# A change to a kernel

A Trainium2 kernel in raw Bass. Each change is traced through the code before it is run; then its result is given, and at the end why.

## The inputs

From the reference program:

~~~python
D_MODEL = 1024
BATCH = 1
SEQ = 256
DEPTH = 1
EPS = 1e-6
CONV_WIDTH = D_MODEL
CONV_K = 3
GDN_HEADS = 8
GDN_DK = 128
GDN_DV = 128
GDN_CONV_K = 4
GDN_CHUNK = 64
GDN_QK = GDN_HEADS * GDN_DK
GDN_VW = GDN_HEADS * GDN_DV
D_FF = 256 * ((8 * D_MODEL // 3 + 255) // 256)
FFN_CONV_K = 3
IN_SPLITS = (CONV_WIDTH, CONV_WIDTH, CONV_WIDTH, GDN_QK, GDN_QK, GDN_VW, GDN_VW, GDN_HEADS, GDN_HEADS, D_MODEL, D_MODEL)
IN_WIDTH = sum(IN_SPLITS)
N_HEADS_A = 8
HEAD_DIM_A = 64
ROPE_DIM_A = HEAD_DIM_A // 4
NOPE_DIM_A = HEAD_DIM_A - ROPE_DIM_A
KV_RANK = 128
IDX_HEADS = 8
IDX_DIM = 32
IDX_ROPE_DIM = IDX_DIM // 4
TOPK_MAX = 256
N_HEADS_B = 8
HEAD_DIM_B = 64
WIDTH_A = N_HEADS_A * HEAD_DIM_A
WIDTH_B = N_HEADS_B * HEAD_DIM_B
MIX_WIDTH = WIDTH_A + WIDTH_B
Q_BLOCK = 128
ROPE_THETA = 500000.0
PEER_HEADS = 8
N_KEYS = 128
N_EXPERTS = N_KEYS * N_KEYS
PEER_KEY_DIM = 128
PEER_TOPK = 16
PEER_CHUNK = 128
IN_COLS = sum(IN_SIZES)
_drawn_inputs = setup_inputs
def setup_inputs(seed=0):
    out = dict(first_inputs(seed))
    for name, value in second_inputs(seed + 1).items():
        if name != "x":
            out[name + "_2"] = value
    return out
def setup_inputs(seed=0):
    import zlib
    import numpy as np
    out = dict(_drawn_inputs(seed))
    spreads = {}
    factors = {'gdn_norm_g': 5.913,
     'norm_ffn_g': 3.335,
     'g_mix_2': 2.732,
     'g_kv_2': 7.882,
     'g_out_a_2': 8.0,
     'g_out_b_2': 8.0,
     'g_ffn_2': 5.813}
    for name, (base, spread) in spreads.items():
        noise = np.random.default_rng([zlib.crc32(name.encode()), seed]).standard_normal(out[name].shape)
        drawn = base * np.exp(spread * noise) if base else spread * noise
        out[name] = jnp.asarray(drawn.astype(out[name].dtype))
    for name, factor in factors.items():
        out[name] = (out[name] * factor).astype(out[name].dtype)
    return out
~~~

## The kernel

This version passes the check below. Parts that the changes do not touch are left out, as marked.

~~~python
from contextlib import ExitStack
import numpy as np
import concourse.bass as bass
from concourse import mybir
F32 = mybir.dt.float32
U32 = mybir.dt.uint32
I32 = mybir.dt.int32
ALU = mybir.AluOpType
ACT = mybir.ActivationFunctionType
AX = mybir.AxisListType
P = 128
S = 256
NT = S // P
D = 1024
KT = D // P
# ... lines 16 to 19 left out
TAKE, PK = 64, 16
# ... lines 21 to 24 left out
FT = FF // P
BANK = 512
LEVELS = 7
BLK = 16
LEVEL0 = 4
BIG = 1e30
C_ID, C_ONE = 0, P
# ... lines 32 to 83 left out
NS = 3
UPS = FT // 2
INPUTS = """x norm_mix_g w_in conv_a_w gdn_conv_w gdn_A_log gdn_dt_bias gdn_norm_g w_a_out w_b_out w_o norm_ffn_g
w_up ffn_conv_w w_down norm_final_g c_2 positions_2 w_ada_2 b_ada_2 g_mix_2 w_in_2 g_kv_2 w_uk_2 w_uv_2 b_forget_2
g_out_a_2 g_out_b_2 w_out_2 g_ffn_2 w_peer_q_2 peer_keys1_2 peer_keys2_2 peer_u_2 peer_v_2 g_final_2""".split()
SEMAPHORES = """const_in const_rest vec_first vec_in rt0_done row_in eps_done vt_ready vt_done rt_done xn_done tr_done hTa hTd pair_ready silu_done
ab_ready ab_dve ab_act gates_done gt_ready gt_done sq_done sum_ready sqrt_done qk_done rows_out rows_in row_done qd_done
dexp_done eg_done tok_ready tok_done kk_ready kk_done pick_done blk_done sub_ready sub_used xt_done xx_ready loff_done lq_ready lq_used ld_ready x_done u_ready u_done w_ready
w_done s1_ready s1_done ws_ready vn_done o_ready o_done osq_done osum_ready osqrt_done y_done mix_done wo_ready x1_done
# ... lines 93 to 96 left out
wuk_zero diag_done pe_used half_done x_final final_done h2_done""".split()
class Chain:
    def __init__(self, eng, sem):
        self.eng, self.sem, self.n = eng, sem, 0
    def __call__(self, ins):
        ins.then_inc(self.sem, 1)
# ... lines 103 to 109 stand in the diff
def att_tick(step):
    return 36 + 4 * step
def att_heads(pr):
# ... lines 113 to 119 stand in the diff
    turns = [len(range(b, PAIR0, 4)) for b in range(4)]
    table, wide, at = {}, 4, PAIR0
    for name in names:
        if name == "|":
            wide = 2
            continue
        b = at % 4 if wide == 4 else len(table) % 2
        table[name] = (at, b, turns[b])
        turns[b] += 1
        at += 1
    return table
PAIR = pair_table()
# ... lines 132 to 140 stand in the diff
def behind(n):
    return min(max(n - lag(n), 0), SETS)
def gather_order():
    order, v = [], 0
    for n in range(SETS):
        while v < behind(n):
# ... lines 147 to 151 left out
PLACE = {who: g for g, who in enumerate(ORDER)}
# ... lines 153 to 161 left out
        turn, before = held.get(i, (0, None))
# ... lines 163 to 166 left out
def weight_blocks(A):
    w_in = A["w_in"][0].rearrange("(k p) n -> p k n", p=P)
    at = {"bg": 0, "cg": 1024, "xv": 2048, "q": 3072, "k": 4096, "v": 5120, "z": 6144, "ga": 7184, "gb": 8208}
    out = []
    count = {}
    def add(name, src, k, n, signal, by):
        count[signal] = count.get(signal, 0) + by
        out.append((name, src, k, n, signal, count[signal]))
    def inp(name, half):
        c = at[name] + half * BANK
# ... lines 177 to 179 left out
    add("ab", w_in[:, :, 7168:7184], KT, 16, "ab_ready", 1)
    inp("z", 0), inp("z", 1)
    for half in range(2):
# ... lines 183 to 185 left out
        inp(name, 0), inp(name, 1)
    for name, w in (("wa", "w_a_out"), ("wb", "w_b_out"), ("wo", "w_o")):
        for half in range(2):
            src = A[w][0].rearrange("(k p) n -> p k n", p=P)[:, :, half * BANK:(half + 1) * BANK]
            add(name, src, KT, BANK, *(("wo_ready", 3 if half == 0 else 1) if name == "wo" else ("pair_ready", 2)))
# ... lines 191 to 198 stand in the diff
    add("down", down[:, FT - 2:FT, :], 2, D, "down_ready", 0)
    w2 = A["w_in_2"][0].rearrange("(k p) n -> p k n", p=P)
    def until(name, src, n, signal, count):
        out.append((name, src, KT, n, signal, count))
    until("tok", w2[:, :, 512:952], 440, "pair_ready", PAIR["tok0"][0] + 1)
# ... lines 204 to 207 left out
    for name, w in (("wout", "w_out_2"), ("wpq", "w_peer_q_2")):
        for half in range(2):
# ... lines 210 to 222 left out
PIECE = {"tok": 0, "qb": 2, "kb": 4, "qa": 6, "vb": 8, "wout": 10, "wpq": 14}
PIECE_DONE = [("piece_used", 1)] + [("pair_ready", PAIR[n][0] + 1) for n in ("tok1", "qb1a", "qb1b", "kb1a", "kb1b")] + [
# ... lines 225 to 227 left out
def program(nc, A, out):
    ctx = ExitStack()
    with ctx:
# ... lines 231 to 237 left out
        xn = sb("xn", [P, NT, D])
        hT = sb("hT", [P, KT, S])
# ... lines 240 to 249 left out
        psum = ctx.enter_context(nc.psum_tensor("psum", [P, 8 * BANK], F32))
        bank = [psum[:, i * BANK:(i + 1) * BANK] for i in range(8)]
        h2 = [psum[:, 4 * BANK:6 * BANK], psum[:, 2 * BANK:4 * BANK]]
        ident = cst[:, C_ID:C_ID + P]
# ... lines 254 to 315 left out
        qpT = region(78, H * P).rearrange("p (h c) -> p h c", h=H)
        scr = [region(82, 2 * H * P).rearrange("p (f h c) -> p f h c", f=2, h=H),
               region(0, 2 * H * P).rearrange("p (f h c) -> p f h c", f=2, h=H)]
        gffn, gfin, keys = region(82, D), region(82, D), region(86, P)
        keysT = sb("keysT", [P, P])
# ... lines 321 to 343 left out
        bank_free = [sem(f"bank_free{i}") for i in range(4)]
        blocks = weight_blocks(A)
        landed = [16 * sum(2 if b[0] in ("up", "ab") else 1 for b in blocks[i % NS:i + 1:NS]) for i in range(len(blocks))]
        def slot(i):
            k, n = blocks[i][2:4]
            return wr[i % NS][:, 0:k * n].rearrange("p (k n) -> p k n", k=k)
        ab = wr[6 % NS][:, 0:KT * (32 + H)].rearrange("p (k n) -> p k n", k=KT)
# ... lines 351 to 361 left out
        def emptied(eng, name):
            _, b, turn = PAIR[name]
            eng.wait_ge(bank_free[b], turn + 1)
        def empties(name):
            return bank_free[PAIR[name][1]]
        def vcol(name, i):
            c = VEC[name][0] + i
            return vec[:, c:c + 1]
        block = ctx.enter_context(nc.Block())
        @block.sync
        def _(sp):
# ... lines 373 to 388 left out
            for i, (name, src, k, cols, _, _) in enumerate(blocks):
# ... lines 390 to 396 left out
                if name == "ab":
                    for g in range(2):
                        sp.dma_start(ab[:, :, 32 * g:32 * g + H], src[:, :, g * H:(g + 1) * H]).then_inc(w_in[i % NS], 16)
# ... lines 400 to 403 left out
                else:
                    sp.dma_start(slot(i), src).then_inc(w_in[i % NS], 16)
# ... lines 406 to 420 left out
                if name == "tok":
# ... lines 422 to 425 left out
                    sp.wait_ge(s["pair_ready"], MOD0 + 9)
# ... lines 427 to 435 left out
            for j in range(2, len(pieces)):
                signal, count = PIECE_DONE[j - 2]
                sp.wait_ge(s[signal], count)
# ... lines 439 to 449 left out
        def _(pe):
            pairs = [0]
            def weights(i):
                pe.wait_ge(w_in[i % NS], landed[i])
            def wide(i, act):
                weights(i)
                for half in range(2):
                    p = pairs[0]
                    if p >= 4:
                        pe.wait_ge(bank_free[p % 4], p // 4)
                    for f in range(2):
                        for k in range(KT):
                            c = (2 * half + f) * P
                            mm = nc.tensor.matmul(bank[p % 4][:, f * S:(f + 1) * S], slot(i)[:, k, c:c + P],
                                                  act[:, k, :], start=k == 0, stop=k == KT - 1)
                    mm.then_inc(s["pair_ready"], 1)
                    pairs[0] += 1
            def claim():
                p = pairs[0]
                if p >= 4:
                    pe.wait_ge(bank_free[p % 4], p // 4)
                pairs[0] += 1
                return p
            def modulation():
                for r in range(8):
                    p = claim()
                    c = 2 * D + r * BANK
                    nc.tensor.matmul(bank[p % 4][:, :], ones, acc[:, c:c + BANK], start=True,
                                     stop=True).then_inc(s["pair_ready"], 1)
                p = claim()
                for f in range(2 * KT):
# ... lines 481 to 495 stand in the diff
            for t in range(NT):
                pe.wait_ge(s["xn_done"], t + 1)
                for b in range(4):
                    for j in range(2):
                        k = 2 * b + j
                        mm = nc.tensor.transpose(bank[4 + b][:, (2 * j + t) * P:(2 * j + t + 1) * P], xn[:, t, k * P:(k + 1) * P], ident)
                    if t == NT - 1:
                        mm.then_inc(s["tr_done"], 1)
            pe.wait_ge(s["vt_done"], 1)
            pe.wait_ge(s["hTa"], 4)
            pe.wait_ge(s["hTd"], 4)
            wide(0, hT)
# ... lines 508 to 513 left out
            for i in range(1, 6):
                wide(i, hT)
            weights(6)
            pe.wait_ge(s["vt_done"], 2)
            for k in range(KT):
                mm = nc.tensor.matmul(bank[4][0:32 + H, 0:S], ab[:, k, :], hT[:, k, :], start=k == 0, stop=k == KT - 1)
            mm.then_inc(s["ab_ready"], 1)
            wide(7, hT)
# ... lines 522 to 587 left out
            for b in range(4):
                pe.wait_ge(bank_free[b], 9)
# ... lines 590 to 641 left out
            wide(19, ya)
            wide(20, ya)
            pe.wait_ge(s["y_done"], 4)
            wide(21, oT)
            wide(22, oT)
            pe.wait_ge(s["mix_done"], 4)
            for t in range(NT):
                for n in range(2):
                    weights(23 + n)
                    for k in range(KT):
# ... lines 652 to 662 stand in the diff
                    if step != m - 1:
                        weights(i)
                    pe.wait_ge(s["act_done"], step + 1)
                    for t in range(NT):
                        for r in range(2):
                            f = 2 * step + r
                            for n in range(2):
                                row = 2 * (step % 2) + r
                                mm = nc.tensor.matmul(bank[4 + 2 * n + t][:, :], act_ffn[:, f, t * P:(t + 1) * P],
                                                      slot(i)[:, row, n * BANK:(n + 1) * BANK],
# ... lines 673 to 677 left out
                if m == UPS - 2:
                    pe.wait_ge(s["ada_used"], 12)
                    modulation()
            for t in range(NT):
                for step in range(UPS - 3, UPS):
                    if t == 0 and step != UPS - 2:
                        weights(i + (step == UPS - 1))
                    pe.wait_ge(s["act_done"], step + 1)
                    for r in range(2):
                        f = 2 * step + r
                        row = 2 * (step % 2) + r
                        for n in range(2):
                            mm = nc.tensor.matmul(bank[4 + 2 * n + t][:, :], act_ffn[:, f, t * P:(t + 1) * P],
                                                  slot(i + (step == UPS - 1))[:, row, n * BANK:(n + 1) * BANK],
# ... lines 692 to 695 left out
            at = {"tok": i, "qb": i + 1, "kb": i + 2, "qa": i + 3, "vb": i + 4, "wout": i + 5, "wpq": i + 7}
            assert i + 9 == len(blocks)
            tiles_of = [slice(t * P, (t + 1) * P) for t in range(NT)]
            def claim_bank(name):
                place, b, turn = PAIR[name]
                assert place == pairs[0], name
                pairs[0] += 1
                pe.wait_ge(bank_free[b], turn)
                return bank[b]
# ... lines 705 to 707 left out
            def turn(name, t, k0, rows_done):
                pe.wait_ge(s["xn_done"], rows_done)
# ... lines 710 to 779 left out
                nc.tensor.matmul(o[:, :], latT, wuv, start=True, stop=True).then_inc(s["pair_ready"], 1)
# ... lines 781 to 809 left out
            def mixed(t, unit):
                br, pr = unit < 4, unit % 4
                if unit == 0:
# ... lines 813 to 815 left out
                    else:
                        for b in (2, 3):
                            pe.wait_ge(bank_free[b], max(v[2] for v in PAIR.values() if v[1] == b) + 1)
# ... lines 819 to 828 left out
            def peer_queries(t, j):
                o = claim_bank(f"pq{t}{j}")
                if t == 0:
                    weights(at["wpq"] + j // 2)
                    w = slot(at["wpq"] + j // 2)[:, :, (j % 2) * 2 * P:(j % 2 + 1) * 2 * P]
                else:
                    w = landed_piece(PIECE["wpq"] + j)
                for f in range(2):
                    for k in range(KT):
                        mm = nc.tensor.matmul(o[:, f * P:(f + 1) * P], w[:, k, f * P:(f + 1) * P], hT[:, k, tiles_of[t]],
                                              start=k == 0, stop=k == KT - 1)
                mm.then_inc(s["pair_ready"], 1)
            def key_scores(t, j):
                emptied(pe, f"pq{t}{j}")
                for half in range(2):
                    o = claim_bank(f"ks{t}{j}{'ab'[half]}")
                    r = slice(64 * half, 64 * half + 64)
                    for f in range(2):
                        mm = nc.tensor.matmul(o[:, f * P:(f + 1) * P], qpT[r, 2 * j + f, :], keysT[r, :], start=True, stop=True)
                    mm.then_inc(s["pair_ready"], 1)
# ... lines 849 to 876 left out
            nc.tensor.transpose(o[:, 0:P], keys, ident).then_inc(s["pair_ready"], 1)
# ... lines 878 to 908 left out
            turn("h1a", 1, 0, 6)
            turn("h1b", 1, 4, 6)
# ... lines 911 to 914 left out
            turn("mb0", 0, 4, 7)
            mixed(0, 7)
            emptied(pe, "mb0")
            for n in range(2):
                weights(at["wout"] + n)
                for k in range(4, KT):
                    nc.tensor.matmul(bank[6 + n][:, :], hT[:, k, tiles_of[0]], slot(at["wout"] + n)[:, k, :], start=k == 4, stop=False)
            turn("ma0", 0, 0, 8)
            emptied(pe, "ma0")
            for n in range(2):
                for k in range(4):
                    mm = nc.tensor.matmul(bank[6 + n][:, :], hT[:, k, tiles_of[0]], slot(at["wout"] + n)[:, k, :], start=False, stop=k == 3)
                mm.then_inc(s["wout_ready"], 1)
            emptied(pe, "h1a")
            emptied(pe, "h1b")
            by_token(1, "tok", 220)
            turn("g0a", 0, 0, 9)
# ... lines 932 to 940 stand in the diff
                key_scores(0, j)
            index_rows(1)
            by_feature(1, "qb", 0)
            by_feature(1, "qb", 1)
            index_scores(1, 0)
            index_scores(1, 1)
# ... lines 947 to 995 left out
        def _(act):
            chain = Chain(act, s["act_chain"])
            A_ = nc.scalar.activation
            def first_stats():
                A_(stat[:, 4:5], eps[:, 0:1], ACT.Sqrt)
                for t in range(NT):
# ... lines 1002 to 1004 left out
                    A_(stat[:, 4 + t:5 + t], stat[:, t:t + 1], ACT.Sqrt, scale=1.0 / D, bias=eps[:, 0:1]).then_inc(s["rt_done" if t else "rt0_done"], 1)
            def tile_stats(t, ready, each=2):
# ... lines 1007 to 1009 left out
                A_(stat[:, 4 + t:5 + t], stat[:, t:t + 1], ACT.Sqrt, scale=1.0 / D, bias=eps[:, 0:1]).then_inc(s["rt_done"], 1)
            def norm_evac(n, scale, bias=None):
                for b in range(2):
                    act.wait_ge(s["tr_done"], 4 * n + b + 1)
                    for f in range(2):
                        k = 2 * b + f
                        src = bank[4 + b][:, f * S:(f + 1) * S]
                        if bias is None:
                            A_(hT[:, k, :], src, ACT.Copy, scale=scale(k)).then_inc(s["hTa"], 1)
                        else:
                            A_(hT[:, k, :], src, ACT.Identity, scale=scale(k), bias=bias(k)).then_inc(s["hTa"], 1)
# ... lines 1021 to 1024 left out
            for p in range(12):
                act.wait_ge(bank_free[p % 4], p // 4 + 1)
# ... lines 1027 to 1032 left out
            def evac(p, dst, f, func):
                A_(dst[:, f:f + 2, :], pair(p), func).then_inc(bank_free[p % 4], 1)
# ... lines 1035 to 1066 left out
            for p in range(28, 36):
                evac(p, sga if p < 32 else sgb, 2 * ((p - 28) % 4), ACT.Sigmoid)
                if p == 29:
                    for g in range(4):
                        act.wait_ge(s["xx_ready"], g + 1)
                        A_(X[:, 4 * g:4 * g + 4, :], bank[4 + g][:, :], ACT.Copy).then_inc(s["x_done"], 1)
            for lv in range(LEVELS - LEVEL0):
                for g in range(4):
                    act.wait_ge(s["lq_ready"], 4 * lv + g + 1)
                    A_(Qs[:, 4 * g:4 * g + 4, :], bank[4 + g][:, :], ACT.Copy).then_inc(s["lq_used"], 1)
            for g in range(4):
                act.wait_ge(s["u_ready"], g + 1)
                A_(u[:, 4 * g:4 * g + 4, :], bank[4 + g][:, :], ACT.Copy).then_inc(s["u_done"], 1)
            for g in range(2):
                act.wait_ge(s["w_ready"], g + 1)
                A_(wT[:, 4 * g:4 * g + 4, :], bank[g][:, :], ACT.Copy).then_inc(s["w_done"], 1)
            for g in range(2):
                act.wait_ge(s["s1_ready"], g + 1)
                A_(S1[:, 4 * g:4 * g + 4, :], bank[2 + g][:, :], ACT.Copy).then_inc(s["s1_done"], 1)
            for n in range(4):
# ... lines 1087 to 1089 left out
                A_(oT[:, 4 * g:4 * g + 4, t * P:(t + 1) * P], src, ACT.Copy).then_inc(s["o_done"], 1)
                A_(sq.rearrange("p (h s) -> p h s", h=H)[:, 4 * g:4 * g + 4, t * P:(t + 1) * P], src,
                   ACT.Square).then_inc(s["osq_done"], 1)
            for b in range(4):
                act.wait_ge(s["osum_ready"], b + 1)
                A_(rn[:, b * BANK:(b + 1) * BANK], bank[4 + b][:, :], ACT.Sqrt, scale=1.0 / P,
# ... lines 1096 to 1102 stand in the diff
                    for r in range(8):
                        src = bank[(MOD0 + r) % 4][:, :]
                        act.wait_ge(s["pair_ready"], MOD0 + r + 1)
                        A_(modb[:, r // 2, (r % 2) * BANK:(r % 2 + 1) * BANK], src, ACT.Copy).then_inc(bank_free[(MOD0 + r) % 4], 1)
                act.wait_ge(bank_free[up_pair(m, 0) % 4], up_pair(m, 0) // 4 + 1)
                if m >= 2:
                    act.wait_ge(s["act_done"], m - 1)
                A_(sg[:, m % 2, :, :], raw2[:, (2 * m) % 4, :, :], ACT.Silu).then_inc(s["up_silu"], 1)
            def turn_evac(name, t, scale, bias=None):
                act.wait_ge(s["pair_ready"], filled(name))
                for k in range(4):
                    src = bank_of(name)[:, k * P:(k + 1) * P]
                    dst = hT[:, (4 if name == f"mb{t}" else 0) + k, t * P:(t + 1) * P]
                    if bias is None:
                        ins = A_(dst, src, ACT.Copy, scale=scale(k))
                    else:
                        ins = A_(dst, src, ACT.Identity, scale=scale(k), bias=bias(k))
                    if k == 3:
                        ins.then_inc(empties(name), 1)
            def copy_bank(name, dst, cols, scale=1.0, func=ACT.Copy, first=0, free=True):
                act.wait_ge(s["pair_ready"], filled(name))
                src = bank_of(name)[:, first:first + cols]
                if len(dst.shape) == 3:
                    src = src.rearrange("p (a c) -> p a c", a=dst.shape[1])
                elif len(dst.shape) == 4:
                    src = src.rearrange("p (a b c) -> p a b c", a=dst.shape[1], b=dst.shape[2])
                ins = A_(dst, src, func, scale=scale)
                if free:
                    ins.then_inc(empties(name), 1)
            def mod_scale(k):
                return modc[:, 1, k:k + 1]
            def mod_shift(k):
                return modc[:, 0, k:k + 1]
            def latent_stats(t):
# ... lines 1137 to 1139 left out
                A_(stat[:, 10 + t:11 + t], stat[:, 8 + t:9 + t], ACT.Sqrt, scale=1.0 / P, bias=eps[:, 0:1]).then_inc(s["lat_rt"], 1)
# ... lines 1141 to 1154 left out
            def exps(t, unit):
                br, pr = int(unit < 4), unit % 4
                emptied(act, f"lg{t}{unit}")
                for f, h in enumerate(att_heads(pr)):
# ... lines 1159 to 1161 left out
                    A_(part, part, ACT.Exp, scale=-1.0, bias=amax[:, m:m + 1], accum_out=ssum[:, c:c + 1]).then_inc(s["exp_done"], 1)
            def copy_turned(t, unit):
# ... lines 1164 to 1167 left out
                A_(pTs[t][:, unit % ring, :], bank_of(f"pT{t}{unit}")[:, 0:2 * (t + 1) * P], ACT.Copy).then_inc(empties(f"pT{t}{unit}"), 1)
            def branch_stats(t, br):
                c = 2 * t + 1 - br
                act.wait_ge(s["orow_done"], c + 1)
                chain(A_(rls[0].rearrange("p r u s -> p (r u s)")[:, 0:BANK], xn[:, t, br * BANK:(br + 1) * BANK], ACT.Square,
                         accum_out=stat[:, 16 + c:17 + c]))
                chain.wait()
                A_(stat[:, 20 + c:21 + c], stat[:, 16 + c:17 + c], ACT.Sqrt, scale=1.0 / BANK, bias=eps[:, 0:1]).then_inc(s["oss_done"], 1)
            def copy_rows(t):
                act.wait_ge(s["xn_done"], 10 + 4 * t)
                A_(h2[t], xn[:, t, :], ACT.Copy).then_inc(s["h2_done"], 1)
            def copy_peer(t, j):
                copy_bank(f"pq{t}{j}", qpT[:, 2 * j:2 * j + 2, :], 2 * P)
            def copy_scores(t, j):
                for half in range(2):
                    copy_bank(f"ks{t}{j}{'ab'[half]}", scr[t][:, half, 2 * j:2 * j + 2, :], 2 * P)
            def soften(head):
                t, h = divmod(head, H)
                mine = gsoft[:, t, h * PK:(h + 1) * PK]
                act.wait_ge(s["best_done"], head + 1)
                A_(mine, mine, ACT.Exp).then_inc(s["soft_done"], 1)
            def activate(head):
                t, h = divmod(head, H)
                cols = slice(h * PK, (h + 1) * PK)
                act.wait_ge(s["dot_done"], (head + 1) * PK)
                A_(wgt[:, t, cols], dots[:, t, cols], ACT.Gelu).then_inc(s["gelu_done"], 1)
            laid, ticks = [0], [0]
            def until(tick):
                while ticks[0] < tick:
                    m = ticks[0]
                    ticks[0] += 1
                    head = m // PK - 1
# ... lines 1200 to 1203 left out
                    while laid[0] < behind(m - 2):
# ... lines 1205 to 1214 left out
                        A_(diag[:, PE_AT[n] % DIAGS, :], ident, ACT.Copy, scale=wgt[:, t, c:c + 1]).then_inc(s["diag_done"], 1)
            tile_stats(0, "x2_done")
            tile_stats(0, "fin_done", 1)
            turn_evac("h0a", 0, mod_scale, mod_shift)
            tile_stats(1, "x2_done")
            tile_stats(1, "fin_done", 1)
            copy_bank("tok0", tokp, 440)
# ... lines 1222 to 1226 left out
            for j in range(4):
                copy_bank(f"sc0{'abcd'[j]}", rls[0][:, j, :, :], 2 * P, scale=IDX ** -0.5, func=ACT.Relu)
# ... lines 1229 to 1232 left out
            copy_bank("qa0", qtok, BANK, scale=0.125)
            copy_turned(0, 0)
            exps(0, 2)
            copy_bank("kn0", ka[:, :, 0:P], BANK)
            copy_bank("va0", va[:, 0, :], BANK)
            copy_turned(0, 1)
            exps(0, 3)
            copy_turned(0, 2)
            copy_bank("qr0", qa, BANK)
            copy_turned(0, 3)
            copy_bank("vb0", vb[:, 0, :], BANK)
# ... lines 1244 to 1256 stand in the diff
            copy_bank("tok1", tokp, 440)
# ... lines 1258 to 1265 stand in the diff
            soften(0)
            copy_index(1)
            copy_q(1, 0)
            copy_q(1, 1)
            forget(1)
            def copy_relu(j):
                if j >= 2:
                    act.wait_ge(s["score_used"], 4 + j - 1)
                copy_bank(f"sc1{'abcd'[j]}", rls[1][:, j % 2, :, :], 2 * S, scale=IDX ** -0.5, func=ACT.Relu)
# ... lines 1275 to 1283 left out
            copy_bank("qa1", qtok, BANK, scale=0.125)
            copy_bank("kn1", ka[:, :, P:S], BANK)
            copy_bank("va1", va[:, 1, :], BANK)
            until(36)
            copy_bank("vb1", vb[:, 1, :], BANK)
            for step in range(UNITS + 1):
                until(att_tick(step) + 1)
                if step == 1:
                    copy_bank("qr1", qa, BANK)
# ... lines 1293 to 1322 left out
            A_(stat[:, 5:6], amax[:, 2:3], ACT.Sqrt, scale=1.0 / D, bias=amax[:, 3:4]).then_inc(s["rt_done"], 1)
        @block.vector
        def _(dve):
            chain = Chain(dve, s["dve_chain"])
            V = nc.vector
            def first_rows():
                for t in range(NT):
# ... lines 1330 to 1332 left out
                    V.tensor_scalar(xn[:, t, :], x[:, t, :], stat[:, 6 + t:7 + t], None, ALU.mult).then_inc(s["xn_done"], 1)
            def norm_evac(n, scale, bias=None):
                for b in range(2, 4):
                    dve.wait_ge(s["tr_done"], 4 * n + b + 1)
                    for f in range(2):
                        k = 2 * b + f
                        V.tensor_scalar(hT[:, k, :], bank[4 + b][:, f * S:(f + 1) * S], scale(k),
                                        bias(k) if bias else None, ALU.mult,
                                        ALU.add if bias else ALU.bypass).then_inc(s["hTd"], 1)
            def conv(dst, src, taps, name, f0, tiles, done):
                for j in range(taps - 1, -1, -1):
# ... lines 1344 to 1346 left out
                    for n in range(2):
                        w = vcol(name, j * tiles + f0[n])
                        if back == 0:
                            ins = V.tensor_scalar(dst[:, n, :], src[:, n, :], w, None, ALU.mult)
                        else:
                            ins = V.scalar_tensor_tensor(out=dst[:, n, back:S], in0=src[:, n, 0:S - back], scalar=w,
                                                         in1=dst[:, n, back:S], op0=ALU.mult, op1=ALU.add)
                        if back == taps - 1 and n == 1 and done is not None:
                            ins.then_inc(done, 1)
# ... lines 1356 to 1387 left out
            first, last = slice(0, 12), slice(12, 24)
# ... lines 1389 to 1417 left out
            for t in range(NT):
                ins = V.tensor_tensor_scan(small[:, 6, t * P:(t + 1) * P], ones[0:H, :], small[:, 5, t * P:(t + 1) * P],
                                           0.0, ALU.mult, ALU.add)
                if t == NT - 1:
                    ins.then_inc(s["gates_done"], 1)
# ... lines 1423 to 1434 left out
            def convolved(p, half):
                for i in range(2):
                    src = pair(p + i)
                    part = ya[:, 4 * half + 2 * i:4 * half + 2 * i + 2, :]
                    dve.wait_ge(bank_free[(p + i - 2) % 4], (p + i - 2) // 4 + 1)
                    chain.wait()
                    V.tensor_tensor(t1, src, part, ALU.mult).then_inc(bank_free[(p + i) % 4], 1)
                    dve.wait_ge(bank_free[(p + i) % 4], (p + i) // 4 + 1)
                    f = 4 * half + 2 * i
                    conv(part, t1, 3, "conv_a_w", (f, f + 1), 8, None)
            def gated_by(p, half):
                chain.wait()
                for i in range(2):
                    src = pair(p + 2 + i)
                    part = ya[:, 4 * half + 2 * i:4 * half + 2 * i + 2, :]
                    V.tensor_tensor(part, src, part, ALU.mult).then_inc(bank_free[(p + 2 + i) % 4], 1)
# ... lines 1451 to 1453 left out
            for b in range(4):
                for f in range(2):
                    for t in range(NT):
                        ins = V.tensor_scalar(DT[:, t * H + 2 * b + f, :], rows[:, 2 * b + f, 0, t * P:(t + 1) * P],
                                              Gtok[:, t, 2 * b + f:2 * b + f + 1], 0.0, ALU.subtract, ALU.min)
                        if f == 1 and t == NT - 1:
                            ins.then_inc(s["row_done"], 1)
# ... lines 1461 to 1463 left out
            for b in range(4):
                dve.wait_ge(s["dexp_done"], b + 1)
                for t in range(NT):
                    c = slice(t * H + 2 * b, t * H + 2 * b + 2)
                    ins = V.tensor_tensor(LT[:, c, :], DT[:, c, :],
                                          rows[:, 2 * b:2 * b + 2, 1, t * P:(t + 1) * P], ALU.mult)
                    if t == NT - 1:
                        ins.then_inc(s["row_done"], 1)
# ... lines 1472 to 1487 left out
            def substitute(rows):
                for r in rows:
# ... lines 1490 to 1492 left out
                    ins = V.tensor_tensor(Ytmp[:, :, rest], row, Y[:, :, r:r + 1].to_broadcast([P, NT * H, BLK - 1 - r]), ALU.mult)
                    chain(ins)
                    chain.wait()
                    ins = V.tensor_tensor(Y[:, :, rest], Y[:, :, rest], Ytmp[:, :, rest], ALU.subtract)
                    if r % 2 or r == BLK - 2:
                        ins.then_inc(s["sub_used"], 1)
# ... lines 1499 to 1522 left out
            for n in range(8):
# ... lines 1524 to 1527 left out
                if n < 4:
                    scale, dst = Gtok[:, t, H + h0:H + h0 + 4], Vb[:, 4 * g:4 * g + 4, :]
                elif t == 0:
                    scale, dst = DT[:, h0:h0 + 4, P - 1], Kd[:, h0:h0 + 4, :]
                else:
                    scale, dst = kbs[:, h0:h0 + 4], Kb[:, h0:h0 + 4, :]
                V.tensor_tensor(dst, src, scale.unsqueeze(2).to_broadcast([P, 4, P]), ALU.mult).then_inc(s["tok_done"], 1)
# ... lines 1535 to 1557 left out
            for b in range(4):
                dve.wait_ge(s["osqrt_done"], b + 1)
                c = slice(b * BANK, (b + 1) * BANK)
                chain(V.reciprocal(rn[:, c], rn[:, c]))
                chain.wait()
                chain(V.scalar_tensor_tensor(out=rn[:, c], in0=rn[:, c], scalar=vcol("gdn_norm_g", 0), in1=zflat[:, c],
# ... lines 1564 to 1566 left out
            for p in range(36, 40):
                part = sga[:, 2 * (p - 36):2 * (p - 36) + 2, :]
                V.tensor_tensor(part, pair(p), part, ALU.mult).then_inc(bank_free[p % 4], 1)
            for p in range(40, 44):
                c = slice(2 * (p - 40), 2 * (p - 40) + 2)
                V.tensor_tensor(sgb[:, c, :], pair(p), sgb[:, c, :], ALU.mult).then_inc(bank_free[p % 4], 1)
                dve.wait_ge(bank_free[p % 4], p // 4 + 1)
# ... lines 1574 to 1576 left out
                chain(V.reciprocal(stat[:, 6 + t:7 + t], stat[:, 4 + t:5 + t]))
                chain.wait()
            def add_to_x(t, ready, count, done):
                for n in range(2):
                    dve.wait_ge(s[ready], count(n))
                    c = slice(n * BANK, (n + 1) * BANK)
# ... lines 1583 to 1593 stand in the diff
                    src = pair(p)
                    if m >= 2:
                        dve.wait_ge(s["act_done"], m - 1)
                    conv(raw2[:, (2 * m + g) % 4, :, :], src, 3, "ffn_conv_w", (g * FT + 2 * m, g * FT + 2 * m + 1), 2 * FT,
                         bank_free[p % 4])
                for j in ADA_AT.get(m, ()):
# ... lines 1600 to 1603 left out
                    for k in range(KT):
                        ins = V.scalar_tensor_tensor(out=part, in0=ada[j % 2][:, k, :], scalar=csil[:, k:k + 1], in1=part,
                                                     op0=ALU.mult, op1=ALU.add)
                        if k == KT - 1:
                            ins.then_inc(s["ada_used"], 1)
                        else:
                            chain(ins)
                            chain.wait()
                if m == UPS - 2:
                    dve.wait_ge(s["pair_ready"], MOD0 + 9)
                    src = bank[(MOD0 + 8) % 4]
                    chain(V.tensor_copy(modc[:, 0, :], src[:, 0:KT]))
                    c = VEC["g_mix_2"][0]
                    V.scalar_tensor_tensor(out=modc[:, 1, :], in0=src[:, KT:2 * KT], scalar=1.0, in1=vec[:, c:c + KT],
                                           op0=ALU.add, op1=ALU.mult).then_inc(bank_free[(MOD0 + 8) % 4], 1)
            def finish_block(t):
# ... lines 1620 to 1628 left out
                V.tensor_scalar(xn[:, t, :], x[:, t, :], stat[:, 6 + t:7 + t], None, ALU.mult).then_inc(s["xn_done"], 1)
            def turn_evac(name, t):
                dve.wait_ge(s["pair_ready"], filled(name))
                for k in range(4, KT):
                    ins = V.tensor_scalar(hT[:, k, t * P:(t + 1) * P], bank_of(name)[:, (k - 4) * P:(k - 3) * P],
                                          modc[:, 1, k:k + 1], modc[:, 0, k:k + 1], ALU.mult, ALU.add)
                    if k == KT - 1:
                        ins.then_inc(empties(name), 1)
# ... lines 1637 to 1682 left out
            def index_sum(t, j):
# ... lines 1684 to 1686 left out
                for b in range(2):
                    src = rls[t][:, j % (4, 2)[t], b, :]
                    w = iws[:, t, 4 * b + j:4 * b + j + 1]
                    if j == 0 and b == 0:
                        ins = V.tensor_scalar(part, src, w, None, ALU.mult)
                    else:
                        ins = V.scalar_tensor_tensor(out=part, in0=src, scalar=w, in1=part, op0=ALU.mult, op1=ALU.add)
                    if b:
                        ins.then_inc(s["score_used"], 1)
# ... lines 1696 to 1716 left out
            def mask_logits(t, unit):
# ... lines 1718 to 1721 left out
                for f in range(2):
                    m = 2 * (UNITS * t + unit) + f
                    ins = V.tensor_tensor_reduce(lgs[t][:, unit % ring, f, :], bank_of(name)[:, f * n:(f + 1) * n],
                                                 neg[t] if unit < 4 else negA[:, 0:n], -1.0, -FAR, ALU.add, ALU.min, amax[:, m:m + 1])
                    if f:
                        ins.then_inc(empties(name), 1)
# ... lines 1728 to 1738 left out
            def branch_norm(t, br):
                c = 2 * t + 1 - br
                dve.wait_ge(s["oss_done"], c + 1)
                dve.wait_ge(s["orow_done"], c + 1)
                chain(V.reciprocal(stat[:, 24 + c:25 + c], stat[:, 20 + c:21 + c]))
                chain.wait()
                part = xn[:, t, br * BANK:(br + 1) * BANK]
                V.tensor_scalar(part, part, stat[:, 24 + c:25 + c], None, ALU.mult).then_inc(s["xn_done"], 1)
# ... lines 1747 to 1751 left out
            def gated_add(t, ready, counts, gate, done, banks):
                for n in range(2):
                    c = slice(n * BANK, (n + 1) * BANK)
# ... lines 1755 to 1758 left out
            def peer_rows(t):
                dve.wait_ge(s["x3_done"], 2 * t + 2)
                inverse_root(t, 8 + t)
                for n in range(2):
                    c = slice(n * BANK, (n + 1) * BANK)
                    chain(V.scalar_tensor_tensor(out=xn[:, t, c], in0=x[:, t, c], scalar=stat[:, 6 + t:7 + t],
                                                 in1=modb[:, 2, c], op0=ALU.mult, op1=ALU.mult))
                    chain.wait()
                    V.tensor_tensor(xn[:, t, c], xn[:, t, c], modb[:, 1, c], ALU.add).then_inc(s["xn_done"], 1)
            def peer_evac(t):
                name = f"g{t}b"
                dve.wait_ge(s["pair_ready"], filled(name))
                V.tensor_copy(hT[:, 4:8, t * P:(t + 1) * P],
                              bank_of(name)[:, :].rearrange("p (k c) -> p k c", k=4)).then_inc(empties(name), 1)
            def route(head, step):
                t, h = divmod(head, H)
                cols = slice(h * PK, (h + 1) * PK)
                halves = range(2)
                first, second = slice(0, 8), slice(8, PK)
                sums = cand[:, 0, :]
                flat = [hot[:, half * S:(half + 1) * S].rearrange("p (j a) -> p j a", a=PK) for half in halves]
# ... lines 1780 to 1787 stand in the diff
                if step == 1:
                    chain.wait()
                    for half in halves:
                        chain(V.max_index(topi[:, half, first], top[:, half, first], scores(half)))
                if step == 2:
                    chain.wait()
                    for half in halves:
                        chain(V.match_replace(scores(half), top[:, half, first], scores(half), FAR))
# ... lines 1796 to 1805 left out
                if step == 5:
                    chain.wait()
                    chain(V.tensor_copy(topf[:, 0:2, :], topi[:, 0:2, :]))
                    chain(V.max(best[:, first], sums))
                if step == 6:
                    chain.wait()
                    chain(V.max_index(bpos[:, first], best[:, first], sums))
                if step == 7:
                    chain.wait()
                    chain(V.match_replace(sums, best[:, first], sums, FAR))
# ... lines 1816 to 1849 left out
            def softmax_sum(head, step):
                t, h = divmod(head, H)
                if step == 0:
                    dve.wait_ge(s["soft_done"], head + 1)
# ... lines 1854 to 1857 left out
            def expert_weights(head):
# ... lines 1859 to 1861 left out
                dve.wait_ge(s["gelu_done"], head + 1)
# ... lines 1863 to 1898 left out
            turn_evac("h0b", 0)
            finish_block(1)
            dve.wait_ge(s["act_done"], UPS)
# ... lines 1902 to 1908 left out
            V.tensor_copy(keysT[:, :], bank_of("key")[:, 0:P]).then_inc(empties("key"), 1)
# ... lines 1910 to 1920 left out
            mask_logits(0, 2)
            for _ in range(3):
                take_round(0)
            mask_taken(0)
            mask_logits(0, 3)
            mask_logits(0, 4)
# ... lines 1927 to 1935 stand in the diff
            gated_add(0, "wout_ready", (1, 2), 0, "x3_done", (6, 7))
            peer_rows(0)
            peer_evac(0)
            rotate_tok(1)
            for step in range(STEPS):
                route(0, step)
# ... lines 1942 to 1987 left out
            for i, n in enumerate(ON_DVE):
# ... lines 1989 to 1992 left out
                if i == 0:
                    ins = V.tensor_scalar(vacc, gring[slot_of], wgt[:, t, c:c + 1], None, ALU.mult)
                else:
                    dve.wait_ge(s["vsum_done"], i)
                    ins = V.scalar_tensor_tensor(out=vacc, in0=gring[slot_of], scalar=wgt[:, t, c:c + 1], in1=vacc,
                                                 op0=ALU.mult, op1=ALU.add)
                ins.then_inc(s["vsum_done"], 1)
# ... lines 2000 to 2020 left out
        def _(pool):
# ... lines 2022 to 2046 left out
            for m in range(UPS):
                p = up_pair(m, 1)
                pool.wait_ge(s["up_silu"], m + 1)
                pool.wait_ge(bank_free[p % 4], p // 4 + 1)
                G.tensor_tensor(act_ffn[:, 2 * m:2 * m + 2, :], sg[:, m % 2, :, :], raw2[:, (2 * m + 1) % 4, :, :],
                                ALU.mult).then_inc(s["act_done"], 1)
            for g in range(2 * SETS):
# ... lines 2054 to 2058 left out
                elif g == 4:
                    pool.wait_ge(s["pair_ready"], filled("pq01"))
                elif g == 8:
                    pool.wait_ge(s["pair_ready"], filled("pq03"))
# ... lines 2063 to 2092 left out
~~~

## The check

Each version is built for the chip and then run in the instruction-level simulator with its race detector on. The run must end, and the outputs must be finite and agree with the reference within bounds. A version can fail by a data race, a semaphore race, a deadlock, NaN or inf, wrong values, a read of memory that it has not written, or a refusal by the build. The simulator fills memory that was never written with NaN and refuses most reads of bytes that still belong to an earlier tile.

## Change 1, to the kernel above

~~~diff
--- before.py
+++ after.py
@@ -103,7 +103,7 @@
         self.n += 1
     def wait(self):
         self.eng.wait_ge(self.sem, self.n)
-PAIR0 = 75
+PAIR0 = 79
 UNITS = 8
 STEPS = 17
 T_TURN, T_WOUT, T_QUERY = 78, 80, 97
@@ -113,7 +113,7 @@
     return (4 * (pr % 2) + pr // 2, 4 * (pr % 2) + pr // 2 + 2)
 def pair_table():
     names = ("h0a h0b tok0 fb0 key qb0a idx0 qb0b sc0a sc0b sc0c sc0d kb0a kb0b lg00 lg01 qa0 lg02 pT00 kn0 va0 lg03 pT01 pT02 qr0 pT03 vb0 "
-             "lg04 lg05 pT04 lg06 pT05 lg07 h1a h1b pT06 pT07 mb0 ma0 tok1 g0a g0b pq00 ks00a ks00b fb1 pq01 ks01a ks01b pq02 ks02a ks02b pq03 ks03a ks03b "
+             "lg04 lg05 pT04 lg06 pT05 lg07 h1a h1b pT06 pT07 mb0 ma0 tok1 g0a g0b pqz pq00 ksz ks00a fb1 pq01 ks01a ks01b pq02 ks02a ks02b pq03 ks03a ks03b "
              "idx1 qb1a qb1b sc1a sc1b kb1a kb1b sc1c sc1d qa1 kn1 va1 vb1 | "
              "lg10 lg11 qr1 pT10 lg12 pT11 lg13 pT12 lg14 pT13 lg15 pT14 lg16 pT15 lg17 pT16 pT17 mb1 ma1 g1a g1b "
              "pq10 ks10a ks10b pq11 ks11a ks11b pq12 ks12a ks12b pq13 ks13a ks13b").split()
@@ -132,9 +132,10 @@
 ON_DVE = tuple(range(232, 254, 2))
 ON_PE = [n for n in range(SETS) if n not in ON_DVE]
 PE_AT = {n: i for i, n in enumerate(ON_PE)}
-MOD0 = 44 + 2 * (UPS - 1)
+NORM0 = 44
+MOD0 = 48 + 2 * (UPS - 1)
 def up_pair(m, g):
-    return 44 + 2 * m + g + (9 if m == UPS - 1 else 0)
+    return 48 + 2 * m + g + (9 if m == UPS - 1 else 0)
 ADA_AT = {1: [0], 2: [1, 2], 3: [3], 4: [4, 5], 5: [6], 6: [7, 8], 7: [9], 8: [10, 11]}
 def lag(n):
     return PK + min(max((n - 40) // 8, 0), 8)
@@ -191,8 +192,8 @@
     up = A["w_up"][0].rearrange("(k p) (g n) -> p k g n", p=P, g=2)
     down = A["w_down"][0].rearrange("(k p) n -> p k n", p=P)
     for m in range(UPS):
-        if m == UPS - 1:
-            count["pair_ready"] += 9
+        if m in (0, UPS - 1):
+            count["pair_ready"] += 9 if m else 4
         add("up", up[:, :, :, 2 * P * m:2 * P * (m + 1)], KT, 4 * P, "pair_ready", 2)
         if m % 2 == 0 and m >= 2:
             add("down", down[:, 2 * m - 4:2 * m, :], 4, D, "down_ready", 2)
@@ -481,15 +482,31 @@
                     mm = nc.tensor.matmul(bank[p % 4][:, f:f + 1], acc[:, f * P:(f + 1) * P], ones[:, 0:1],
                                           start=True, stop=True)
                 mm.then_inc(s["pair_ready"], 1)
-            def norm_turn(n):
-                pe.wait_ge(s["xn_done"], (2, 4, 6, 10)[n])
-                for b in range(4):
-                    for i in range(4):
-                        k, t = 2 * b + i // 2, i % 2
-                        mm = nc.tensor.transpose(bank[4 + b][:, i * P:(i + 1) * P], xn[:, t, k * P:(k + 1) * P], ident)
-                    mm.then_inc(s["tr_done"], 1)
-                pe.wait_ge(s["hTa"], 4 * (n + 1))
-                pe.wait_ge(s["hTd"], 4 * (n + 1))
+            def turn_tile(t):
+                pe.wait_ge(s["xn_done"], 3 + t)
+                for b in range(2):
+                    p = claim()
+                    for j in range(4):
+                        mm = nc.tensor.transpose(bank[p % 4][:, j * P:(j + 1) * P], xn[:, t, (4 * b + j) * P:(4 * b + j + 1) * P], ident)
+                    mm.then_inc(s["pair_ready"], 1)
+            def wide_by_tile(i, act, first):
+                for t in range(NT):
+                    if t:
+                        turn_tile(1)
+                    for b in range(2):
+                        pe.wait_ge(bank_free[(first + 2 * t + b) % 4], first // 4 + 1)
+                    weights(i)
+                    for half in range(2):
+                        p = first + 4 + half
+                        for f in range(2):
+                            for k in range(KT):
+                                c = (2 * half + f) * P
+                                o = f * S + t * P
+                                mm = nc.tensor.matmul(bank[p % 4][:, o:o + P], slot(i)[:, k, c:c + P], act[:, k, t * P:(t + 1) * P],
+                                                      start=k == 0, stop=k == KT - 1)
+                        if t:
+                            mm.then_inc(s["pair_ready"], 1)
+                pairs[0] += 2
             pe.wait_ge(s["const_in"], 16)
             pe.wait_ge(s["vec_first"], 16 * VEC_FIRST)
             nc.tensor.transpose(bank[0][:, 0:P], vrow[:, 0, :], ident).then_inc(s["vt_ready"], 1)
@@ -652,11 +669,15 @@
                         mm = nc.tensor.matmul(bank[4 + 2 * n + t][:, :], sgb[:, k, t * P:(t + 1) * P],
                                               slot(23 + n)[:, k, :], start=k == 0, stop=k == KT - 1)
                     mm.then_inc(s["wo_ready"], 1)
-            norm_turn(1)
+                    if t == 1 and n == 0:
+                        turn_tile(0)
             i = 25
             for m in range(UPS):
                 assert blocks[i][0] == "up"
-                wide(i, hT)
+                if m == 0:
+                    wide_by_tile(i, hT, NORM0)
+                else:
+                    wide(i, hT)
                 i += 1
                 downs = [m - 2, m - 1] if m % 2 == 0 and 2 <= m < UPS - 1 else []
                 for step in downs:
@@ -932,9 +953,21 @@
             turn("g0b", 0, 4, 10)
             emptied(pe, "g0a")
             emptied(pe, "g0b")
-            peer_queries(0, 0)
+            for h, name in enumerate(("pqz", "pq00")):
+                o = claim_bank(name)
+                weights(at["wpq"])
+                for k in range(KT):
+                    mm = nc.tensor.matmul(o[:, 0:P], slot(at["wpq"])[:, k, h * P:(h + 1) * P], hT[:, k, tiles_of[0]],
+                                          start=k == 0, stop=k == KT - 1)
+                mm.then_inc(s["pair_ready"], 1)
             emptied(pe, "key")
-            key_scores(0, 0)
+            for h, (query, name) in enumerate((("pqz", "ksz"), ("pq00", "ks00a"))):
+                emptied(pe, query)
+                o = claim_bank(name)
+                for half in range(2):
+                    r = slice(64 * half, 64 * half + 64)
+                    mm = nc.tensor.matmul(o[:, half * P:(half + 1) * P], qpT[r, h, :], keysT[r, :], start=True, stop=True)
+                mm.then_inc(s["pair_ready"], 1)
             forget(1)
             for j in range(1, 4):
                 peer_queries(0, j)
@@ -1096,7 +1129,10 @@
                    bias=eps[:, 0:1]).then_inc(s["osqrt_done"], 1)
             for t in range(NT):
                 tile_stats(t, "x1_done")
-            norm_evac(1, lambda k: vcol("norm_ffn_g", k))
+                act.wait_ge(s["pair_ready"], NORM0 + 2 * t + 1)
+                for k in range(4):
+                    ins = A_(hT[:, k, t * P:(t + 1) * P], bank[2 * t][:, k * P:(k + 1) * P], ACT.Copy, scale=vcol("norm_ffn_g", k))
+                ins.then_inc(bank_free[2 * t], 1)
             A_(csil[:, :], vec[:, VEC["c_2"][0]:VEC["c_2"][0] + KT], ACT.Silu).then_inc(s["c_done"], 1)
             for m in range(UPS):
                 if m == UPS - 1:
@@ -1244,13 +1280,13 @@
             exps(0, 4)
             exps(0, 5)
             copy_turned(0, 4)
-            branch_stats(0, 1)
             exps(0, 6)
             copy_turned(0, 5)
             exps(0, 7)
-            turn_evac("h1a", 1, mod_scale, mod_shift)
             copy_turned(0, 6)
             copy_turned(0, 7)
+            branch_stats(0, 1)
+            turn_evac("h1a", 1, mod_scale, mod_shift)
             turn_evac("mb0", 0, lambda k: vcol("g_out_b_2", k))
             branch_stats(0, 0)
             tile_stats(0, "x3_done")
@@ -1258,8 +1294,10 @@
             copy_bank("g0a", hT[:, 0:4, 0:P], BANK)
             latent_stats(1)
             copy_rows(0)
-            copy_peer(0, 0)
-            copy_scores(0, 0)
+            copy_bank("pqz", qpT[:, 0, :], P)
+            copy_bank("pq00", qpT[:, 1, :], P)
+            copy_bank("ksz", scr[0][:, :, 0, :], 2 * P)
+            copy_bank("ks00a", scr[0][:, :, 1, :], 2 * P)
             for j in range(1, 4):
                 copy_peer(0, j)
                 copy_scores(0, j)
@@ -1583,11 +1621,14 @@
                     V.tensor_tensor(x[:, t, c], x[:, t, c], bank[4 + 2 * n + t][:, :], ALU.add).then_inc(s[done], 1)
             for t in range(NT):
                 add_to_x(t, "wo_ready", lambda n: 2 * t + n + 1, "x1_done")
-            dve.wait_ge(s["x1_done"], 4)
-            for t in range(NT):
+                dve.wait_ge(s["x1_done"], 2 * t + 2)
                 inverse_root(t, 2 + t)
                 V.tensor_scalar(xn[:, t, :], x[:, t, :], stat[:, 6 + t:7 + t], None, ALU.mult).then_inc(s["xn_done"], 1)
-            norm_evac(1, lambda k: vcol("norm_ffn_g", k))
+                dve.wait_ge(s["pair_ready"], NORM0 + 2 * t + 2)
+                for k in range(4, KT):
+                    ins = V.tensor_scalar(hT[:, k, t * P:(t + 1) * P], bank[2 * t + 1][:, (k - 4) * P:(k - 3) * P],
+                                          vcol("norm_ffn_g", k), None, ALU.mult)
+                ins.then_inc(bank_free[2 * t + 1], 1)
             for m in range(UPS):
                 for g in range(2):
                     p = up_pair(m, g)
@@ -1780,8 +1821,8 @@
                 def scores(half):
                     return scr[t][:, half, h, :]
                 if step == 0:
-                    emptied(dve, f"ks{t}{h // 2}a")
-                    emptied(dve, f"ks{t}{h // 2}b")
+                    for name in (("ksz", "ks00a")[head:head + 1] or (f"ks{t}{h // 2}a", f"ks{t}{h // 2}b")):
+                        emptied(dve, name)
                     chain.wait()
                     for half in halves:
                         chain(V.max(top[:, half, first], scores(half)))
@@ -1927,9 +1968,9 @@
             mask_logits(0, 5)
             branch_rows(0, 1)
             mask_logits(0, 6)
-            branch_norm(0, 1)
             mask_logits(0, 7)
             turn_evac("h1b", 1)
+            branch_norm(0, 1)
             branch_rows(0, 0)
             branch_norm(0, 0)
             gain_evac(0)
~~~

### Trace

1. The hunks, in order.
- `PAIR0` 75 to 79: start and turn counts of `pair_table`.
- Names: `pq00 ks00a ks00b` become `pqz pq00 ksz ks00a`, one entry more.
- `NORM0 = 44`; `MOD0` and `up_pair` move up by 4.
- `weight_blocks`: `pair_ready` count gains 4 at m = 0.
- `norm_turn` removed; `turn_tile` and `wide_by_tile` added (banks 0 to 3, `xn_done`, `bank_free`).
- `turn_tile(0)` placed inside the `wo` loop; m = 0 uses `wide_by_tile`.
- PE peer queries and key scores for heads 0 and 1 are written out: `qpT`, `keysT`, claimed banks.
- ACT evacuates banks 0 and 2 into `hT` per tile.
- ACT: `branch_stats(0, 1)` and `turn_evac("h1a")` move later.
- ACT: four `copy_bank` calls into `qpT` and `scr[0]`.
- DVE: per-tile norm, evacuation of banks 1 and 3.
- `route` step 0 waits on the new names.
- DVE: `branch_norm(0, 1)` moves after `turn_evac("h1b", 1)`.

2. Pair counts. Pairs 44 to 47 are the four turns, on banks 0, 1, 2, 3. Up pairs for m = 0 to 9 are 48 to 67 when UPS = 11 (D_FF = 2816, FT = 22). `MOD0` = 68, modulation takes 68 to 76, and the last up takes `48 + 20 + g + 9` = 77 and 78. The next free place is 79, equal to `PAIR0`. In `wide_by_tile`, `pairs[0]` goes 46, then 48 after `turn_tile(1)`, then 50. The increments arrive in the order 45, 46, 47, 48, 49, 50, because only t = 1 signals for pairs 48 and 49. `weight_blocks` gives block 25 the count 44 + 4 + 2 = 50, which agrees.

3. Table banks. Every bank is computed from `at % 4` before the bar and `len(table) % 2` after it. The extra name shifts banks and parity, and both producers and consumers read `PAIR`, so the turns stay consistent. The uses of `PAIR` in omitted lines cannot be checked.

4. Waits in the turns. `turn_tile(0)` waits for `xn_done` 3, which DVE gives after `add_to_x(0)` (`wo_ready` 1 and 2) and `inverse_root(0, 2)`. The matmuls behind `wo_ready` 1 and 2 are issued on PE before it, so no cycle forms through them. `claim()` waits for `bank_free` 11, given by pairs 40 to 43. ACT waits for `pair_ready` 45 and then 47; DVE waits for 46 and 48. `turn_tile(1)` needs `xn_done` 4, after `wo_ready` 4, which is issued earlier. Banks 0 and 2 are read by ACT only, banks 1 and 3 by DVE only.

5. `wide_by_tile`. At t = 0 it waits for `bank_free[0]` and `[1]` at 12: the evacuations of pairs 44 and 45, so tile 0 of `hT` is complete and banks 0 and 1 are free. At t = 1 it waits for `bank_free[2]` and `[3]` at 12, covering tile 1. Does `start=True` spoil a neighbour group? Each group of 8 matmuls finishes before the next starts, and the Trainium skill's page "PSUM — Partial Sum Buffer" states that the first matmul clears the written bits and leaves the data. Columns `f * S + t * P` fill 0 to 511 once each.

6. Removed waits. `tr_done`, `hTa` and `hTd` no longer advance past their first round, and the printed later turns use `pair_ready`. `hTa` and `hTd` also kept PE from rewriting banks 4 to 7. The `down` matmuls at m = 2 wait for `act_done` 1, which follows DVE's `conv`, itself after pair 47's evacuation and `x1_done` 4. That chain orders the reuse. The `xn` rewrite in `finish_block` comes after `down` results, long after the turns.

7. Reordered attention tail. `xn_done` keeps its order of producers: 7 for `branch_norm(0, 1)`, 8 for `branch_norm(0, 0)`. Does ACT's later `h1a` evacuation close a cycle? Names lg07, h1a, h1b, pT06, pT07, mb0, ma0 are consecutive. pT07 shares a bank with lg07, pT06 with pT05, mb0 with h1a, ma0 with h1b. `copy_turned(0, 6)` and `(0, 7)` therefore need no h1a release. `branch_stats(0, 1)` needs `orow_done` 1, given before `mask_logits(0, 6)`. mb0 needs `xn_done` 7 and the h1a release, and both precede `turn_evac("mb0")`. No cycle appears in the printed lines.

8. New queries. `pqz` and `pq00` each write `o[:, 0:P]` in a claimed bank after `g0a` and `g0b` are emptied. ACT copies them in PE order to `qpT[:, 0, :]` and `qpT[:, 1, :]`. `emptied(pe, query)` orders each read of `qpT[r, h, :]`. `copy_bank("ksz", scr[0][:, :, 0, :], 2 * P)` has a 3-dimensional destination with a = 2, so column block `half` lands in `scr[0][:, half, 0, :]`, as `scores(half)` expects.

9. `route`. For head 0 the slice gives `("ksz",)`, for head 1 `("ks00a",)`, and for heads from 2 an empty tuple, so the old names apply. `ks00b` is no longer looked up.

10. New key scores. Do the two matmuls of one name conflict? With `half` = 0 the operands are `qpT[0:64, h, :]` and `keysT[0:64, :]`, output `o[:, 0:128]`. With `half` = 1 they are partitions 64 to 127, output `o[:, 128:256]`. The Trainium skill's page "TensorE: Matmul & The Clock Gate" states that the operands' start partition fixes the row tile and that matmuls in distinct row groups run concurrently. These two are row tiles 0 and 64, both writing all 128 partitions of the same bank `o`. `claim_bank(name)` now stands outside the `half` loop, and no wait lies between the two matmuls; only the second increments `pair_ready`. The old `key_scores` claimed one bank per `half`, so each bank saw a single row tile.

11. The PSUM page of the Trainium skill states that different row tiles cannot access one bank at the same time, that software must synchronise them, and that two such writes into one bank and quadrant raised the collision error. Disjoint columns do not help, since the rule is by bank and quadrant. Program order of matmuls gives ordered start and end but permits overlap. The pair in `ksz` is thus an unsynchronised PSUM bank conflict, repeated in `ks00a`.

12. Weighing. The counts, turns and reordered waits close on printed lines. The one fault found is the row-tile pair of step 10, present on every schedule because no semaphore separates the two writes. It should be met first at `ksz`, as a PSUM bank conflict. A refusal at build time is possible, and the detector may not model this overlap, in which case the values would be right. The forecast is a data race.

Verdict before the run: it fails with a data race (chance of passing: 27 in 100).

### Result

The version failed with a data race.

~~~text
PsumBankConflict: PSUM bank conflict (core 0): PE WRITE(psum) and the earlier PE WRITE(psum) both use PSUM bank 3, partitions 0-31, and nothing orders them: the earlier instruction is PE instruction #1837 and engine PE is only synchronized with PE instructions through #1828. PSUM collision: two Tensor Engine matmuls from different row tiles (stationary operands at SBUF partitions 0 and 64, tiling mode 64x128) write the same PSUM bank quadrant (partitions 0-127 and 0-127) without ordering. The PE array runs different row tiles of one tiling mode concurrently; on trn2 this is NRT error 1004 (PSUM_COLLISION) at 4 or more fp32 columns per matmul and silently wrong sums at 1-2 columns.
Prior Instruction I-2445 :  PE Matmult wait:S[bank_free3]>=30 out=[dt.float32@psum_set+1536:[[4096, 128], [1, 128]]] in=[dt.float32@keysT_set:[[128, 64], [1, 128]], dt.float32@arena_set+19968:[[28160, 64], [1, 128]]] start_tensor_calc=True stop_tensor_calc=True tile_size=(64, 128) tile_position=(0, 0) 
Current Instruction I-2446 :  PE Matmult out=[dt.float32@psum_set+1664:[[4096, 128], [1, 128]]] in=[dt.float32@keysT_set+8192:[[128, 64], [1, 128]], dt.float32@arena_set+1822208:[[28160, 64], [1, 128]]] start_tensor_calc=True stop_tensor_calc=True tile_size=(64, 128) tile_position=(64, 0)  update:S[pair_ready]++1
~~~

## Trying a fix

Step 10 found this fault: I-2445 (`tile_position=(0, 0)`) and I-2446 (`(64, 0)`) are the two `half` matmuls of one key-score bank, here bank 3, with PE synchronised only through #1828. Each head needs a completion wait between its halves; `ks00a` repeats the omission.

~~~diff
--- before.py
+++ after.py
@@ -968,4 +968,7 @@
                     r = slice(64 * half, 64 * half + 64)
                     mm = nc.tensor.matmul(o[:, half * P:(half + 1) * P], qpT[r, h, :], keysT[r, :], start=True, stop=True)
+                    if half == 0:
+                        mm.then_inc(s["tr_done"], 1)
+                        pe.wait_ge(s["tr_done"], 5 + h)
                 mm.then_inc(s["pair_ready"], 1)
             forget(1)
~~~

The first half now signals completion and PE waits before the other row tile writes the bank, for both heads. The opening transposes leave `tr_done` at 4, so 5 and 6 fit, while every `pair_ready` place stays unchanged. The main risks are a left-out use of `tr_done` and a later fault hidden by this stop, likely in the reordered tail or routing. A pass is more likely than not. Chance of passing: 73 in 100.

The patched version passed the check.

The run confirms that one completion wait between the halves satisfies the check for both heads; the patched version was not run on a chip. The patch cures the fault and gives up the overlap of the two halves. "Each head needs a completion wait between its halves" is too narrow: a separate bank for each half, as in `key_scores`, would also do. The printed lines show no other place to mend.

## Why change 1 failed

The PSUM page cited in step 11 gives the deciding rule: different row tiles of one tiling mode may not write one bank and quadrant unsynchronised, even in disjoint columns. Before the change, `key_scores` used the same row slices but claimed a bank per `half`, which protected these lines. The fault is real on a chip too: that page reports error 1004 for such writes at 4 or more fp32 columns per matmul, and here there are 128 (not run on a chip).

The trace in hindsight. The forecast was right. Steps 10 and 11 decided it and hold. The result settles both doubts of step 12: the build did not refuse the kernel, and the detector models the overlap. Step 12's "met first at `ksz`" is borne out as well, since bank 3 and the wait for 30 are those of `ksz`, though the trace never computed the bank. Steps 2, 6 and 7 rested partly on left-out lines: the definition of `FF`, `finish_block`, the waits inside `copy_turned` and `mask_logits`, and the `orow_done` increment, which no printed line shows. The patched version passed, so the check found no second fault behind the first.

To carry over. When a change merges matmuls into one PSUM bank, compare the start partitions of their SBUF operands. If they differ, as 0 and 64 do here, the matmuls are in one tiling mode, and the outputs share a quadrant, each needs its own bank, or a wait or an explicit drain between them, whatever the columns.
